# A change to a kernel

A Trainium2 kernel in Tile for eight cores. Each change is traced through the code before it is run; then its result is given, and at the end why.

## The inputs

From the reference program:

~~~python
D_MODEL = 1024
BATCH = 1
SEQ = 512
DEPTH = 2
N_EVEN = (DEPTH + 1) // 2
N_ODD = DEPTH // 2
A_HEADS = 8
A_HEAD_DIM = 64
IDX_HEADS = 4
IDX_DIM = 64
TOPK_MAX = 256
Q_BLOCK = 128
B_HEADS = 4
B_DK = 64
B_DV = 128
GLA_RANK = 16
GLA_TAU = 16.0
GLA_CHUNK = 64
C_WIDTH = D_MODEL
CONV_WIDTH = 31
REL_BUCKETS = 32
REL_MAX_EXACT = 16
REL_MAX_DIST = 128
EPS = 1e-6
A_W = A_HEADS * A_HEAD_DIM
B_KW = B_HEADS * B_DK
B_VW = B_HEADS * B_DV
EVEN_SPLIT = [A_W, A_W, A_W, A_W,
              IDX_HEADS * IDX_DIM, IDX_DIM, IDX_HEADS,
              B_KW, B_KW, B_VW, B_VW, GLA_RANK]
EVEN_COLS = int(sum(EVEN_SPLIT))
ODD_SPLIT = [C_WIDTH, C_WIDTH, C_WIDTH]
ODD_COLS = int(sum(ODD_SPLIT))
MIX_W = A_W + B_VW
kernel_name = "hybrid_dsa_gla_conformer_block"
_drawn_inputs = setup_float32
def setup_float32(seed: int = 0) -> dict:
    key = jax.random.key(0)
    ks = jax.random.split(key, 20)
    f32 = jnp.float32
    nrm = lambda k, shape, s: jax.random.normal(k, shape, f32) * s
    return {
        "x": nrm(ks[0], (BATCH, SEQ, D_MODEL), 1.0),
        "rel_bias": nrm(ks[1], (REL_BUCKETS, A_HEADS), 0.5),
        "norm_even": 1.0 + nrm(ks[2], (N_EVEN, D_MODEL), 0.02),
        "w_in_even": nrm(ks[3], (N_EVEN, D_MODEL, EVEN_COLS), D_MODEL ** -0.5),
        "w_gla_lr": nrm(ks[4], (N_EVEN, GLA_RANK, B_KW), GLA_RANK ** -0.5),
        "b_gla_lr": nrm(ks[5], (N_EVEN, B_KW), 0.1),
        "gla_norm": 1.0 + nrm(ks[6], (N_EVEN, B_DV), 0.02),
        "w_out_even": nrm(ks[7], (N_EVEN, MIX_W, D_MODEL), MIX_W ** -0.5),
        "norm_odd": 1.0 + nrm(ks[8], (N_ODD, D_MODEL), 0.02),
        "w_in_odd": nrm(ks[9], (N_ODD, D_MODEL, ODD_COLS), D_MODEL ** -0.5),
        "conv_w": nrm(ks[10], (N_ODD, CONV_WIDTH, C_WIDTH), CONV_WIDTH ** -0.5),
        "conv_b": nrm(ks[11], (N_ODD, C_WIDTH), 0.02),
        "conv_ln_g": 1.0 + nrm(ks[12], (N_ODD, C_WIDTH), 0.02),
        "conv_ln_b": nrm(ks[13], (N_ODD, C_WIDTH), 0.02),
        "w_out_odd": nrm(ks[14], (N_ODD, C_WIDTH, D_MODEL), C_WIDTH ** -0.5),
        "norm_f": 1.0 + nrm(ks[15], (D_MODEL,), 0.02),
    }
def setup_float32(seed=0):
    import zlib
    import numpy as np
    out = dict(_drawn_inputs(seed))
    spreads = {}
    factors = {'norm_even': 2.949,
     'b_gla_lr': 2.97,
     'gla_norm': 6.568,
     'norm_odd': 6.336,
     'conv_b': 4.409,
     'conv_ln_g': 7.643,
     'conv_ln_b': 8.0,
     'norm_f': 2.864}
    for name, (base, spread) in spreads.items():
        noise = np.random.default_rng([zlib.crc32(name.encode()), seed]).standard_normal(out[name].shape)
        drawn = base * np.exp(spread * noise) if base else spread * noise
        out[name] = __import__('jax').numpy.asarray(drawn.astype(out[name].dtype))
    for name, factor in factors.items():
        out[name] = (out[name] * factor).astype(out[name].dtype)
    return out
def setup_inputs():
    return {k: jnp.asarray(v).astype(jnp.bfloat16) for k, v in setup_float32(0).items()}
~~~

## The kernel

This version passes the check below.

~~~python
import math
from contextlib import ExitStack
import numpy as np
import ml_dtypes
from concourse import mybir
import concourse.bass as bass
BF = mybir.dt.bfloat16
F32 = mybir.dt.float32
I16 = mybir.dt.int16
AF = mybir.ActivationFunctionType
OP = mybir.AluOpType
AX = mybir.AxisListType
ALL = ("core_a", "core_b", "hbm")
GRP = [list(range(8))]
EPS = 1e-6
NEG = -30000.0
def input_shard_spec():
    return {
        "x": (None, ALL, None),
        "conv_w": (None, None, ALL),
        "conv_b": (None, ALL),
    }
def _bucket(d):
    if d < 16:
        return d
    v = np.float32(np.log(np.float32(d) / np.float32(16))) / np.float32(math.log(8.0)) * np.float32(16)
    return min(16 + int(np.float32(v)), 31)
def _consts():
    cb = np.zeros((128, 448), np.float32)
    i2 = np.concatenate([np.eye(64), np.eye(64)], 1)
    cb[:64, 0:128] = i2
    cb[64:, 128:256] = i2
    for j in range(2):
        cb[64 * j : 64 * j + 64, 256:320] = np.arange(64)[:, None] <= np.arange(64)[None, :]
        cb[64 * j : 64 * j + 64, 320 + 64 * j : 384 + 64 * j] = np.eye(64)[::-1]
    oh = np.zeros((33, 1024), np.float32)
    for u in range(1024):
        d = 511 - u
        oh[32 if d < 0 else _bucket(d), u] = 1.0
    tab = np.zeros((8, 16), np.float32)
    for c in range(8):
        tab[c, :8] = np.arange(8) < c
        tab[c, 8] = 64 * c
        tab[c, 9] = 64 * c - 320
    b16 = lambda a: a.astype(ml_dtypes.bfloat16)
    return b16(cb), b16(oh), tab
def kernel(tc, ins, outs):
    nc = tc.nc
    V, S, G, T = nc.vector, nc.scalar, nc.gpsimd, nc.tensor
    out = outs[0]
    cb_np, oh_np, tab_np = _consts()
    cb_d = nc.inline_tensor(cb_np, name="kc_bf")
    oh_d = nc.inline_tensor(oh_np, name="kc_oh")
    tab_d = nc.inline_tensor(tab_np, name="kc_tab")
    rdram = nc.dram_tensor("relbias_tab", [8, 1024], BF)
    ET = mybir.EngineType
    def gated(inst, dep):
        tc.add_manual_dep(inst.ins, dep.name, mybir.DependencyInfo(mybir.DependencyClass.Sync, mybir.DependencyReason.DATA), reason="queue order")
    with tc.sbuf_pool(name="sb", bufs=1) as P, tc.sbuf_pool(name="sw", bufs=4) as PW, tc.psum_pool(name="psl", bufs=4) as PL, tc.psum_pool(
        name="psa", bufs=4
    ) as PA, tc.manual_schedule(engines={ET.PE, ET.SP, ET.Activation, ET.DVE, ET.Pool}), ExitStack() as es:
        TAGS = {"junk0": "jk", "junk1": "jk", "junk2": "jk"}
        for a, b in (
            ("xg", "thg"),
            ("xh", "tht"),
            ("rl0", "dc"),
            ("rl1", "dg_"),
            ("bias", "nn"),
            ("cp", "sc"),
            ("oh", "x1"),
            ("rsb", "pay"),
            ("xl", "hn1"),
            ("az", "ln"),
            ("ez", "thl"),
            ("lz", "sl_"),
            ("nz", "xf"),
        ):
            TAGS[a] = TAGS[b] = "sh_" + a
        def st(shape, dt, name):
            if name in ("wk", "wv", "wq", "wqk", "wvb", "wga"):
                return PW.tile(shape, dt, name=name, tag="w8")
            return P.tile(shape, dt, name=name, tag=TAGS.get(name, name))
        def ps(shape, name, dt=F32):
            return PA.tile(shape, dt, name=name, tag="ps")
        def psl(shape, name, dt=F32):
            return PL.tile(shape, dt, name=name, tag="psl")
        kiA = st([64, 8, 64], F32, "kiA")
        kTA = st([128, 8, 256], BF, "kTA")
        vA = st([128, 4, 512], BF, "vA")
        kvA = st([128, 8, 260], BF, "kvA")
        h1A = st([128, 8, 512], BF, "h1A")
        rec = st([128, 8, 128], BF, "rec")
        yA = st([128, 8, 512], BF, "yA")
        RX = dict(kiA=kiA, kTA=kTA, vA=vA, kvA=kvA, h1A=h1A, rec=rec, yA=yA)
        cc = es.enter_context(tc.collective(replica_groups=GRP, shared_outs=[t[:] for t in RX.values()], sems=len(RX)))
        SEM = dict(zip(RX, cc.sems))
        mhalf = st([128, 1], F32, "mhalf")
        V.memset(mhalf[:], -0.5)
        warm = st([128, 1], F32, "warm")
        S.activation(warm[:], mhalf[:], AF.Exp)
        x2 = st([128, 512], BF, "x2")
        nc.sync.dma_start(out=x2[0:64, :], in_=ins["x"][0, :, 0:512])
        S.dma_start(out=x2[64:128, :], in_=ins["x"][0, :, 512:1024])
        vecg = st([8, 128], BF, "vecg")
        S.dma_start(out=vecg[:], in_=ins["norm_even"][0].rearrange("(k p) -> k p", p=128))
        we = ins["w_in_even"][0].rearrange("(k p) n -> p k n", p=128)
        wkw = st([128, 8, 68], BF, "wkw")
        nc.sync.dma_start(out=wkw[:], in_=we[:, :, 2304:2372])
        wqi = st([128, 8, 256], BF, "wqi")
        nc.sync.dma_start(out=wqi[:], in_=we[:, :, 2048:2304])
        cb = st([128, 448], BF, "cb")
        S.dma_start(out=cb[:], in_=cb_d[:, :])
        wglr = st([17, 256], BF, "wglr")
        S.dma_start(out=wglr[0:16, :], in_=ins["w_gla_lr"][0])
        S.dma_start(out=wglr[16:17, :], in_=ins["b_gla_lr"][0:1, :])
        dif = st([128, 256], F32, "dif")
        G.iota(dif[:], [[1, 256]], base=0, channel_multiplier=-1, allow_small_or_imprecise_dtypes=True)
        tb = st([128, 256], F32, "tb")
        for u in range(2):
            sl = slice(64 * u, 64 * u + 64)
            G.iota(tb[sl, :], [[1, 256]], base=1 + 256 * u, channel_multiplier=0, allow_small_or_imprecise_dtypes=True)
        G.tensor_scalar(tb[:], tb[:], -(2.0 ** -110), None, OP.mult)
        idt = st([128, 128], BF, "idt")
        wz = st([128, 512], BF, "wz")
        V.memset(wz[:], 0.0)
        V.tensor_scalar(idt[:], dif[:, 0:128], 0.0, None, OP.is_equal)
        ident = idt[:]
        id32 = st([128, 128], F32, "id32")
        V.tensor_scalar(id32[:], dif[:, 0:128], 0.0, None, OP.is_equal)
        pairm = st([128, 2, 64], F32, "pairm")
        V.tensor_tensor(
            pairm[:], id32[:, 0:64].unsqueeze(1).to_broadcast([128, 2, 64]), id32[:, 64:128].unsqueeze(1).to_broadcast([128, 2, 64]), OP.add
        )
        ones32 = st([64, 128], F32, "ones32")
        V.memset(ones32[:], 1.0)
        def spin(n, name):
            p_ = ps([128, 512], "spin" + name)
            for i in range(n):
                T.matmul(p_[:], lhsT=wz[:, 0:128], rhs=wz[:], start=True, stop=True)
        spin(6, "0")
        pid = nc.sync.partition_id()
        tab = st([128, 16], F32, "tab")
        nc.sync.dma_start(out=tab[:], in_=tab_d[bass.ds(pid, 1), :].to_broadcast([128, 16]))
        relb = st([33, 8], BF, "relb")
        V.memset(relb[32:33, :], NEG)
        G.dma_start(out=relb[0:32, :], in_=ins["rel_bias"][:, :])
        oh = st([33, 1024], BF, "oh")
        G.dma_start(out=oh[:], in_=oh_d[:, :])
        i2l = cb[:, 0:128]
        i2u = cb[:, 128:256]
        tri = cb[:, 256:320]
        rev = cb[:, 320:448]
        ones_k = st([128, 128], BF, "ones_k")
        V.memset(ones_k[:], 1.0 / 1024.0)
        def rms_scale(ss, name):
            pt = ps([128, 1], name + "_ps")
            T.matmul(pt[:], lhsT=pairm[:].rearrange("p a t -> p (a t)"), rhs=ss[:], start=True, stop=True)
            ms = st([128, 1], F32, name + "_ms")
            V.tensor_scalar(ms[:], pt[:], 1.0 / 1024.0, EPS, OP.mult, OP.add)
            r = st([128, 1], F32, name + "_r")
            G.tensor_tensor(r[:], ms[:], mhalf[:], OP.pow)
            return r
        def col_bcast(col, n, name):
            d = st([n, n], F32, name + "_d")
            V.tensor_scalar(d[:], id32[0:n, 0:n], col, None, OP.mult)
            pt = ps([128, n], name + "_p")
            T.matmul(pt[:], lhsT=ones32[0:n, :], rhs=d[:], start=True, stop=True)
            return pt
        def gcol(v, base):
            return v[:, base : base + 8].rearrange("p (nh j) -> p j nh", nh=2).unsqueeze(3).to_broadcast([128, 4, 2, 64])
        junk0 = st([128, 512], BF, "junk0")
        ss0 = st([128, 1], F32, "ss0")
        S.activation(junk0[:], x2[:], AF.Square, accum_out=ss0[:])
        pt0 = ps([128, 4, 128], "pt0", BF)
        for j in range(4):
            T.transpose(pt0[:, j, :], x2[:, 128 * j : 128 * j + 128], ident)
        pv = ps([128, 8], "pv", BF)
        T.transpose(pv[:], vecg[:], ident[0:8, 0:8])
        vg = st([128, 8], F32, "vg")
        V.tensor_copy(vg[:], pv[:])
        xg = st([128, 4, 2, 64], F32, "xg")
        V.tensor_tensor(xg[:], pt0[:].rearrange("p j (nh t) -> p j nh t", nh=2), gcol(vg, 0), OP.mult)
        r0 = rms_scale(ss0, "r0")
        spin(3, "a")
        xh = st([128, 4, 2, 64], BF, "xh")
        S.copy(xh[:], xg[:])
        xl = st([128, 4, 2, 64], BF, "xl")
        V.tensor_tensor(xl[:], xg[:], xh[:], OP.subtract)
        pr0 = col_bcast(r0[0:64, :], 64, "r0b")
        rbc = st([128, 64], F32, "rbc")
        S.copy(rbc[:], pr0[:])
        def hk(k):
            return hT[:, k % 4, k // 4, :]
        def proj_T(dst_ps, w, c0, m):
            for k in range(8):
                T.matmul(dst_ps, lhsT=w[:, k, c0 : c0 + m], rhs=hk(k), start=(k == 0), stop=(k == 7))
        def xparts():
            for a, xt in enumerate((xh, xl)):
                for k in range(8):
                    yield a * 8 + k, k, xt[:, k % 4, k // 4, :]
        pki = ps([64, 64], "pki")
        for i, k, xk in xparts():
            T.matmul(pki[:], lhsT=wkw[:, k, 0:64], rhs=xk, start=(i == 0), stop=(i == 15))
        kiT = st([64, 64], F32, "kiT")
        t_ki = V.tensor_tensor(kiT[:], pki[:], rbc[0:64, :], OP.mult).ins
        cc.remote_dma_broadcast_einops(kiA[:], kiT[:], remote_sem=SEM["kiA"], repeat="R p f -> S p R f")
        cc.wait_inc(SEM["kiA"], 16, acquire=[kiA[:]])
        hT = st([128, 4, 2, 64], BF, "hT")
        G.tensor_tensor(
            hT[:].rearrange("p j n t -> p (j n) t"), xg[:].rearrange("p j n t -> p (j n) t"), rbc[:].unsqueeze(1).to_broadcast([128, 8, 64]), OP.mult
        )
        cp = st([128, 256], F32, "cp")
        for u in range(2):
            sl = slice(64 * u, 64 * u + 64)
            V.tensor_scalar(cp[sl, :], dif[sl, :], tab[sl, 8 + u : 9 + u], -1.0e30, OP.is_gt, OP.mult)
        V.tensor_tensor(cp[:], cp[:], tb[:], OP.add)
        pqi = ps([64, 4, 64], "pqi")
        for h in range(4):
            for i, k, xk in xparts():
                T.matmul(pqi[:, h, :], lhsT=wqi[:, k, 64 * h : 64 * h + 64], rhs=xk, start=(i == 0), stop=(i == 15))
        qiT = st([64, 4, 64], F32, "qiT")
        S.copy(qiT[:], pqi[:])
        pw = ps([128, 4], "pw")
        for j in range(2):
            for i, k, xk in xparts():
                T.matmul(pw[64 * j : 64 * j + 64, :], lhsT=xk, rhs=wkw[:, k, 64:68], start=(i == 0), stop=(i == 15))
        wcol = st([128, 4], F32, "wcol")
        V.tensor_copy(wcol[:], pw[:])
        wd = st([128, 2, 64], F32, "wd")
        for pr in range(2):
            for j in range(2):
                sl = slice(64 * j, 64 * j + 64)
                V.tensor_scalar(wd[sl, pr, :], ident[sl, 64 * j : 64 * j + 64], wcol[sl, 2 * pr + j : 2 * pr + j + 1], None, OP.mult)
        def wload(name, c0, dep=None):
            w = st([128, 8, 512], BF, name)
            d = nc.sync.dma_start(out=w[:], in_=we[:, :, c0 : c0 + 512])
            if dep is not None:
                gated(d, dep)
            return w
        wgb = st([128, 8, 528], BF, "wgb")
        nc.sync.dma_start(out=wgb[:], in_=we[:, :, 3396:3924])
        wqk = wload("wqk", 2372, t_ki)
        wvb = wload("wvb", 2884)
        wk = wload("wk", 512)
        kif = kiA[:].rearrange("p r t -> p (r t)")
        pscore = ps([128, 256], "pscore")
        T.matmul(pscore[:], lhsT=id32[:], rhs=cp[:], start=True, stop=False, skip_group_check=True)
        rl = []
        for pr in range(2):
            psc = ps([128, 512], f"psc{pr}")
            T.matmul(psc[:], lhsT=qiT[:, 2 * pr : 2 * pr + 2, :].rearrange("p h t -> p (h t)"), rhs=kif, start=True, stop=True)
            r = st([128, 512], F32, f"rl{pr}")
            if pr == 0:
                S.activation(r[:], psc[:], AF.Relu)
            else:
                V.tensor_scalar(r[:], psc[:], 0.0, None, OP.max)
            rl.append(r)
        for pr in range(2):
            for u in range(2):
                T.matmul(
                    pscore[64 * u : 64 * u + 64, :],
                    lhsT=wd[:, pr, :],
                    rhs=rl[pr][:, 256 * u : 256 * u + 256],
                    start=False,
                    stop=(pr == 1),
                    skip_group_check=True,
                )
        work = st([128, 256], F32, "work")
        sc = st([128, 256], F32, "sc")
        srt = st([128, 16, 8], F32, "srt")
        for b in range(16):
            srct = pscore if b == 0 else work
            V.max(srt[:, b, :], srct[:])
            if b == 0:
                S.copy(sc[:], pscore[:])
            if b < 15:
                V.match_replace(out=work[:], in_to_replace=srt[:, b, :], in_values=srct[:], imm_value=-3.0e38)
        srf = srt[:].rearrange("p b e -> p (b e)")
        swp = st([128, 128], F32, "swp")
        V.tensor_copy(swp[0:64, :], srf[64:128, ::-1])
        V.tensor_copy(swp[64:128, :], srf[0:64, ::-1])
        top = st([128, 128], F32, "top")
        V.tensor_tensor(top[:], srf, swp[:], OP.max)
        thr = st([128, 1], F32, "thr")
        V.tensor_reduce(thr[:], top[:], AX.X, OP.min)
        pen = st([128, 256], BF, "pen")
        V.tensor_scalar(pen[:], sc[:], thr[:], NEG, OP.is_lt, OP.mult)
        tri32 = st([64, 64], F32, "tri32")
        G.tensor_scalar(tri32[:], tri[0:64, :], -1.0, None, OP.mult)
        lrT = st([17, 64], BF, "lrT")
        G.memset(lrT[:], 1.0)
        sf = [st([128, 2, 16], F32, f"sf{i}") for i in range(4)]
        for t in sf:
            G.memset(t[:], 0.0)
        plr = ps([16, 64], "plr")
        proj_T(plr[:], wgb, 512, 16)
        S.copy(lrT[0:16, :], plr[:])
        pz = ps([64, 256], "pz")
        T.matmul(pz[:], lhsT=lrT[:], rhs=wglr[:], start=True, stop=True)
        az = st([64, 256], F32, "az")
        S.activation(az[:], pz[:], AF.Abs)
        ez = st([64, 256], F32, "ez")
        S.activation(ez[:], az[:], AF.Exp, scale=-1.0)
        nz = st([64, 256], F32, "nz")
        S.activation(nz[:], pz[:], AF.Relu, scale=-1.0)
        lz = st([64, 256], F32, "lz")
        S.activation(lz[:], ez[:], AF.Ln, bias=1.0)
        la = st([64, 256], F32, "la")
        G.tensor_tensor(la[:], nz[:], lz[:], OP.add)
        pqk = ps([128, 4, 64], "pqk")
        for i in (2, 3, 0, 1):
            proj_T(pqk[:, i, :], wqk, 128 * i, 128)
        qkb = st([128, 4, 64], F32, "qkb")
        S.copy(qkb[:, 2:4], pqk[:, 2:4])
        S.mul(qkb[:, 0:2], pqk[:, 0:2], 0.125)
        pvb = ps([128, 512], "pvb")
        for k in range(8):
            for j in range(2):
                T.matmul(pvb[64 * j : 64 * j + 64, :], lhsT=hk(k), rhs=wvb[:, k, :], start=(k == 0), stop=(k == 7))
        pbc = ps([128, 2, 64], "pbc")
        for hp in range(2):
            T.matmul(pbc[:, hp, :], lhsT=la[:, 128 * hp : 128 * hp + 128], rhs=tri32[:], start=True, stop=True)
        bc = st([128, 2, 2, 32], F32, "bc")
        S.copy(bc[:].rearrange("p a s t -> p a (s t)"), pbc[:])
        dm = st([128, 2, 2, 32], F32, "dm")
        ref = bc[:, :, :, 15:16]
        G.tensor_tensor(dm[:], bc[:], ref.to_broadcast([128, 2, 2, 32]), OP.subtract)
        dmc = st([128, 2, 2, 32], F32, "dmc")
        G.tensor_scalar(dmc[:], dm[:], 640.0, -640.0, OP.min, OP.max)
        e2 = st([128, 2, 2, 32], F32, "e2")
        S.activation(e2[:], dmc[:], AF.Exp, scale=-1.0 / 16)
        fin = st([128, 3, 2, 2], F32, "fin")
        refs = bc[:, :, :, 15]
        G.tensor_copy(fin[:, 0], refs)
        G.tensor_tensor(fin[:, 1], bc[:, :, 1, 31:32].to_broadcast([128, 2, 2]), refs, OP.subtract)
        G.tensor_tensor(fin[:, 2], bc[:, :, 1, 15:16].to_broadcast([128, 2, 2]), refs, OP.subtract)
        fex = st([128, 3, 2, 2], F32, "fex")
        S.activation(fex[:], fin[:], AF.Exp, scale=1.0 / 16)
        vb = st([128, 512], BF, "vb")
        S.copy(vb[:], pvb[:])
        q1 = st([128, 2, 2, 32], BF, "q1")
        k1 = st([128, 2, 2, 32], BF, "k1")
        fl = lambda t: t[:].rearrange("p a s t -> p (a s t)")
        G.tensor_tensor(fl(k1), qkb[:, 2:4].rearrange("p a t -> p (a t)"), fl(e2), OP.mult)
        q2 = st([128, 2, 2, 32], BF, "q2")
        k2 = st([128, 2, 2, 32], BF, "k2")
        kB = st([128, 2, 2, 32], BF, "kB")
        def fbc(i):
            return fex[:, i].unsqueeze(3).to_broadcast([128, 2, 2, 32])
        G.tensor_tensor(k2[:], k1[:], fbc(1), OP.mult)
        pgb = ps([128, 256], "pgb")
        for k in range(8):
            for hp in range(2):
                T.matmul(pgb[64 * hp : 64 * hp + 64, :], lhsT=hk(k), rhs=wgb[:, k, 256 * hp : 256 * hp + 256], start=(k == 0), stop=(k == 7))
        rsb = st([8, 1024], BF, "rsb")
        for n2 in range(2):
            pr8 = ps([8, 512], f"pr8{n2}")
            T.matmul(pr8[:], lhsT=relb[:], rhs=oh[:, 512 * n2 : 512 * n2 + 512], start=True, stop=True)
            S.copy(rsb[:, 512 * n2 : 512 * n2 + 512], pr8[:])
        nc.sync.dma_start(out=rdram[:, :], in_=rsb[:])
        bias = st([128, 4, 512], BF, "bias")
        for j in range(2):
            src = bass.AP(rdram, pid * (-64) + (448 + 1024 * j), [[1, 64], [2048, 4], [1, 512]])
            nc.sync.dma_start(out=bias[64 * j : 64 * j + 64], in_=src)
        wq = wload("wq", 0)
        pkt = ps([64, 2, 128], "pkt", BF)
        for hp in range(2):
            T.transpose(pkt[:, hp, :], k2[:, hp].rearrange("p s t -> p (s t)"), ident)
        kk = st([64, 2, 128], BF, "kk")
        S.copy(kk[:], pkt[:])
        pkv = ps([128, 2, 128], "pkv")
        for hp in range(2):
            for j in range(2):
                h = 2 * hp + j
                T.matmul(pkv[64 * j : 64 * j + 64, hp, :], lhsT=kk[:, hp, 64 * j : 64 * j + 64], rhs=vb[0:64, 128 * h : 128 * h + 128], start=True, stop=True)
        kvs = st([128, 260], BF, "kvs")
        G.tensor_copy(kvs[:, 256:258], bc[:, :, 1, 31])
        G.tensor_tensor(kvs[:, 258:260], bc[:, :, 1, 31], kvs[:, 256:258], OP.subtract)
        t_kv = S.copy(kvs[:, 0:256], pkv[:].rearrange("p a e -> p (a e)")).ins
        cc.remote_dma_broadcast_einops(kvA[:], kvs[:], remote_sem=SEM["kvA"], repeat="R p f -> S p R f")
        cc.wait_inc(SEM["kvA"], 16, acquire=[kvA[:]])
        e1 = st([128, 2, 2, 32], F32, "e1")
        S.activation(e1[:], dmc[:], AF.Exp, scale=1.0 / 16)
        pk = ps([128, 4, 64], "pk")
        for hp in range(4):
            proj_T(pk[:, hp, :], wk, 128 * hp, 128)
        kT = st([128, 4, 64], BF, "kT")
        t_k = S.copy(kT[:], pk[:]).ins
        cc.remote_dma_broadcast_einops(kTA[:], kT[:].rearrange("p h t -> p (h t)"), remote_sem=SEM["kTA"], repeat="R p f -> S p R f")
        cc.wait_inc(SEM["kTA"], 16, acquire=[kTA[:]])
        wv = wload("wv", 1024, t_k)
        vec = st([57, 128], BF, "vec")
        nc.sync.dma_start(out=vec[0:8, :], in_=ins["norm_odd"][0].rearrange("(k p) -> k p", p=128))
        nc.sync.dma_start(out=vec[8:16, :], in_=ins["conv_ln_g"][0].rearrange("(k p) -> k p", p=128))
        nc.sync.dma_start(out=vec[16:24, :], in_=ins["conv_ln_b"][0].rearrange("(k p) -> k p", p=128))
        nc.sync.dma_start(out=vec[24:25, :], in_=ins["gla_norm"][0:1, :])
        nc.sync.dma_start(out=vec[25:26, :], in_=ins["conv_b"][0:1, :])
        nc.sync.dma_start(out=vec[26:57, :], in_=ins["conv_w"][0])
        nf = st([128, 512], BF, "nf")
        for nh in range(2):
            nc.sync.dma_start(
                out=nf[64 * nh : 64 * nh + 64, :],
                in_=ins["norm_f"][nh * 512 : nh * 512 + 512].unsqueeze(0).to_broadcast([64, 512]),
            )
        wga = wload("wga", 1536)
        G.tensor_tensor(fl(q1), qkb[:, 0:2].rearrange("p a t -> p (a t)"), fl(e1), OP.mult)
        G.tensor_tensor(kB[:], k1[:], fbc(2), OP.mult)
        G.tensor_tensor(q2[:], q1[:], fbc(0), OP.mult)
        thb = st([128, 256], F32, "thb")
        S.activation(thb[:], pgb[:], AF.Tanh, scale=0.5)
        gbs = st([128, 256], F32, "gbs")
        S.copy(gbs[:], pgb[:])
        gb1 = st([128, 256], F32, "gb1")
        S.activation(gb1[:], thb[:], AF.Identity, bias=1.0)
        pat = ps([128, 2, 64], "pat")
        for hp in range(2):
            for j in range(2):
                sl = slice(64 * j, 64 * j + 64)
                T.matmul(pat[sl, hp, 0:32], lhsT=k1[sl, hp].rearrange("p s t -> p (s t)"), rhs=q1[sl, hp, 0, :], start=True, stop=True)
                T.matmul(pat[sl, hp, 32:64], lhsT=kB[sl, hp].rearrange("p s t -> p (s t)"), rhs=q1[sl, hp, 1, :], start=True, stop=True)
        at = st([128, 2, 64], BF, "at")
        at0 = st([128, 2, 64], BF, "at0")
        S.copy(at0[:], pat[:])
        G.tensor_tensor(at[:], at0[:], tri.unsqueeze(1).to_broadcast([128, 2, 64]), OP.mult)
        mskb = tab[:, 0:8].unsqueeze(1).to_broadcast([128, 2, 8])
        bla = st([128, 2, 8], F32, "bla")
        kvt = kvA[:, :, 256:260].rearrange("p m (i a) -> p i a m", i=2)
        G.tensor_tensor(bla[:], kvt[:, 0], kvt[:, 1], OP.add)
        G.tensor_tensor(sf[0][:, :, 0:7], bla[:, :, 1:8], mskb[:, :, 1:8], OP.mult)
        for i, d in enumerate((1, 2, 4)):
            G.tensor_tensor(sf[i + 1][:, :, 0:8], sf[i][:, :, 0:8], sf[i][:, :, d : d + 8], OP.add)
        wex = st([128, 2, 8], F32, "wex")
        S.activation(wex[:], sf[3][:, :, 0:8], AF.Exp, scale=1.0 / 16)
        wm = st([128, 8, 2], F32, "wm")
        G.tensor_tensor(wm[:].rearrange("p m a -> p a m"), wex[:], mskb, OP.mult)
        qw = st([128, 8, 2, 64], BF, "qw")
        G.tensor_tensor(
            qw[:],
            q2[:].rearrange("p a s t -> p a (s t)").unsqueeze(1).to_broadcast([128, 8, 2, 64]),
            wm[:].unsqueeze(3).to_broadcast([128, 8, 2, 64]),
            OP.mult,
        )
        gb2 = st([128, 256], F32, "gb2")
        G.tensor_tensor(gb2[:], gb1[:], gbs[:], OP.mult)
        pq = ps([128, 4, 64], "pq")
        for hp in range(4):
            proj_T(pq[:, hp, :], wq, 128 * hp, 128)
        qT = st([128, 4, 64], BF, "qT")
        S.mul(qT[:], pq[:], 0.125)
        lg = []
        for hp in range(4):
            pl = psl([128, 512], f"lg{hp}")
            T.matmul(pl[:], lhsT=rev, rhs=bias[:, hp, :], start=True, stop=False, skip_group_check=True)
            for j in range(2):
                sl = slice(64 * j, 64 * j + 64)
                T.matmul(
                    pl[sl, :],
                    lhsT=qT[sl, hp, :],
                    rhs=kTA[sl, :, 64 * hp : 64 * hp + 64],
                    start=False,
                    stop=False,
                    skip_group_check=True,
                )
            lg.append(pl)
        pobs = [ps([128, 128], f"pob{j}") for j in range(2)]
        for m in range(-1, 8):
            for h in range(4):
                hp, j = h // 2, h % 2
                sl = slice(64 * j, 64 * j + 64)
                po_ = pobs[j][64 * hp : 64 * hp + 64, :]
                if m < 0:
                    T.matmul(po_, lhsT=at[sl, hp, :], rhs=vb[sl, 128 * h : 128 * h + 128], start=True, stop=False)
                else:
                    T.matmul(po_, lhsT=qw[sl, m, hp, :], rhs=kvA[sl, m, 128 * hp : 128 * hp + 128], start=False, stop=(m == 7))
        sso = st([128, 2], F32, "sso")
        jo = st([128, 128], BF, "jo")
        for j in range(2):
            S.activation(jo[:], pobs[j][:], AF.Square, accum_out=sso[:, j : j + 1])
        mso = st([128, 2], F32, "mso")
        G.tensor_scalar(mso[:], sso[:], 1.0 / 128.0, EPS, OP.mult, OP.add)
        rso = st([128, 2], F32, "rso")
        G.tensor_tensor(rso[:], mso[:], mhalf[:].to_broadcast([128, 2]), OP.pow)
        pvv = ps([128, 256], "pvv")
        for k in range(8):
            for nh in range(2):
                T.matmul(pvv[64 * nh : 64 * nh + 64, :], lhsT=hk(k), rhs=wv[:, k, 256 * nh : 256 * nh + 256], start=(k == 0), stop=(k == 7))
        vo = st([64, 512], BF, "vo")
        S.copy(vo[:, 0:256], pvv[0:64, :])
        t_v = S.copy(vo[:, 256:512], pvv[64:128, :]).ins
        cc.remote_dma_broadcast_einops(vA[:], vo[:], remote_sem=SEM["vA"], repeat="R (q p) f -> S (R p) q f", sizes={"q": 4, "p": 16})
        cc.wait_inc(SEM["vA"], 16, acquire=[vA[:]])
        obn = st([128, 256], BF, "obn")
        for j in range(2):
            S.mul(obn[:, 128 * j : 128 * j + 128], pobs[j][:], rso[:, j : j + 1])
        ob = st([128, 256], BF, "ob")
        G.tensor_tensor(ob[:], gb2[:], obn[:], OP.mult)
        woe = st([128, 8, 1024], BF, "woe")
        for kh in (1, 0):
            d = nc.sync.dma_start(
                out=woe[:, 4 * kh : 4 * kh + 4], in_=ins["w_out_even"][0, 512 * kh : 512 * kh + 512].rearrange("(k p) n -> p k n", p=128)
            )
            gated(d, t_v)
        wodd = st([128, 3, 8, 128], BF, "wodd")
        wo_src = ins["w_in_odd"][0].rearrange("(k p) n -> p k n", p=128)
        for g3 in range(3):
            nc.sync.dma_start(out=wodd[:, g3], in_=wo_src[:, :, bass.ds(pid * 128 + g3 * 1024, 128)])
        pvt = ps([128, 57], "pvt", BF)
        T.transpose(pvt[:], vec[:], ident[0:57, 0:57])
        vt = st([128, 57], F32, "vt")
        S.copy(vt[:], pvt[:])
        gn2 = st([128, 1], F32, "gn2")
        G.tensor_scalar(gn2[:], vt[:, 24:25], 0.5, None, OP.mult)
        mix = st([128, 8, 64], BF, "mix")
        for hp in range(4):
            T.matmul(lg[hp][:, 0:256], lhsT=i2l, rhs=pen[:], start=False, stop=False, skip_group_check=True)
            T.matmul(lg[hp][:, 256:512], lhsT=i2u, rhs=pen[:], start=False, stop=True, skip_group_check=True)
        pga = ps([128, 4, 64], "pga")
        for hp in range(4):
            proj_T(pga[:, hp, :], wga, 128 * hp, 128)
        sm = st([128, 4], F32, "sm")
        p, ptp = [], []
        for hp in range(4):
            mx = st([128, 1], F32, f"mx{hp}")
            V.tensor_reduce(mx[:], lg[hp][:], AX.X, OP.max, negate=True)
            p_ = st([128, 4, 8, 16], BF, f"p{hp}")
            S.activation(p_[:], lg[hp][:].rearrange("p (r q s) -> p q r s", r=8, q=4), AF.Exp, bias=mx[:], accum_out=sm[:, hp : hp + 1])
            p.append(p_)
        tha = st([128, 4, 64], F32, "tha")
        S.activation(tha[:], pga[:], AF.Tanh, scale=0.5)
        pT = st([128, 4, 4, 128], BF, "pT")
        poa = ps([128, 4, 64], "poa")
        for hp in range(4):
            rs = st([128, 1], F32, f"rs{hp}")
            V.reciprocal(rs[:], sm[:, hp : hp + 1])
            dr = st([128, 128], BF, f"dr{hp}")
            V.tensor_scalar(dr[:], ident, rs[:], None, OP.mult)
            pt_ = psl([128, 4, 128], f"ptp{hp}")
            for q in range(4):
                T.matmul(pt_[:, q, :], lhsT=p[hp][:, q].rearrange("p r s -> p (r s)"), rhs=dr[:], start=True, stop=True)
            ptp.append(pt_)
            if hp == 1:
                V.tensor_copy(pT[:, 0], ptp[0][:])
        S.copy(pT[:, 1], ptp[1][:])
        V.tensor_copy(pT[:, 2], ptp[2][:])
        S.copy(pT[:, 3], ptp[3][:])
        sga = st([128, 4, 64], F32, "sga")
        V.scalar_tensor_tensor(
            sga[:].rearrange("p h t -> p (h t)"), tha[:].rearrange("p h t -> p (h t)"), 1.0, pga[:].rearrange("p h t -> p (h t)"), OP.add, OP.mult
        )
        pmb = ps([128, 2, 128], "pmb", BF)
        for j in range(2):
            T.transpose(pmb[:, j, :], ob[:, 128 * j : 128 * j + 128], ident)
        S.mul(mix[:, 4:8, :].rearrange("p (a j) t -> p j a t", a=2), pmb[:].rearrange("p j (a t) -> p j a t", a=2), gn2[:])
        px1 = ps([128, 512], "px1")
        def out0(ks):
            for k in ks:
                for nh in range(2):
                    T.matmul(
                        px1[64 * nh : 64 * nh + 64, :], lhsT=mix[:, k, :], rhs=woe[:, k, 512 * nh : 512 * nh + 512], start=(k == 4), stop=(k == 3)
                    )
        out0(range(4, 8))
        for hp in range(4):
            for j in range(2):
                h = 2 * hp + j
                for q in range(4):
                    T.matmul(
                        poa[64 * j : 64 * j + 64, hp, :],
                        lhsT=vA[:, q, 64 * h : 64 * h + 64],
                        rhs=pT[:, hp, q, 64 * j : 64 * j + 64],
                        start=(q == 0),
                        stop=(q == 3),
                    )
        V.scalar_tensor_tensor(mix[:, 0:4, :], poa[:], 0.5, sga[:], OP.mult, OP.mult)
        out0(range(0, 4))
        x1 = st([128, 512], F32, "x1")
        V.tensor_tensor(x1[:], px1[:], x2[:], OP.add)
        ss1 = st([128, 1], F32, "ss1")
        junk1 = st([128, 512], BF, "junk1")
        S.activation(junk1[:], x1[:], AF.Square, accum_out=ss1[:])
        r1 = rms_scale(ss1, "r1")
        hn1 = st([128, 512], BF, "hn1")
        V.tensor_scalar(hn1[:], x1[:], r1[:], None, OP.mult)
        pt1 = ps([128, 4, 128], "pt1", BF)
        for j in range(4):
            T.transpose(pt1[:, j, :], hn1[:, 128 * j : 128 * j + 128], ident)
        h1 = st([128, 4, 2, 64], BF, "h1")
        t_h1 = V.tensor_tensor(h1[:], pt1[:].rearrange("p j (nh t) -> p j nh t", nh=2), gcol(vt, 0), OP.mult).ins
        cc.remote_dma_broadcast_einops(h1A[:], h1[:].rearrange("p j n t -> p (j n t)"), remote_sem=SEM["h1A"], repeat="R p f -> S p R f")
        cc.wait_inc(SEM["h1A"], 16, acquire=[h1A[:]])
        dg = st([128, 31, 128], BF, "dg")
        wc2 = st([128, 31], F32, "wc2")
        G.tensor_scalar(wc2[:], vt[:, 26:57], 0.5, None, OP.mult)
        for i in range(31):
            S.mul(dg[:, i, :], ident, wc2[:, i : i + 1])
        upad = st([128, 30 + 512], BF, "upad")
        G.memset(upad[:, 0:30], 0.0)
        woo = st([128, 8, 1024], BF, "woo")
        d = nc.sync.dma_start(out=woo[:], in_=ins["w_out_odd"][0].rearrange("(k p) n -> p k n", p=128))
        gated(d, t_h1)
        spin(16, "2")
        pp = []
        for g3 in range(3):
            pg = psl([128, 512], f"pp{g3}")
            for k in range(8):
                kc = ((k % 4) * 2 + k // 4) * 64
                T.matmul(pg[:], lhsT=wodd[:, g3, k, :], rhs=h1A[:, :, kc : kc + 64], start=(k == 0), stop=(k == 7))
            pp.append(pg)
        thg = st([128, 512], F32, "thg")
        S.activation(thg[:], pp[1][:], AF.Tanh, scale=0.5)
        V.scalar_tensor_tensor(upad[:, 30:542], thg[:], 1.0, pp[0][:], OP.add, OP.mult)
        pay = st([128, 8, 2, 64], BF, "pay")
        tht = st([128, 512], F32, "tht")
        S.activation(tht[:], pp[2][:], AF.Tanh, scale=0.5)
        V.scalar_tensor_tensor(
            pay[:, :, 1, :], tht[:].rearrange("p (r t) -> p r t", r=8), 1.0, pp[2][:].rearrange("p (r t) -> p r t", r=8), OP.add, OP.mult
        )
        py = psl([128, 512], "py")
        for i in range(31):
            T.matmul(py[:], lhsT=dg[:, i, :], rhs=upad[:, i : i + 512], start=(i == 0), stop=(i == 30))
        S.activation(pay[:, :, 0, :], py[:].rearrange("p (r t) -> p r t", r=8), AF.Identity, bias=vt[:, 25:26])
        cc.remote_dma_broadcast_einops(rec[:], pay[:].rearrange("p r a t -> p r (a t)"), remote_sem=SEM["rec"], rearrange="R p S f -> S p R f")
        cc.wait_inc(SEM["rec"], 16, acquire=[rec[:]])
        pmu = ps([128, 64], "pmu")
        for k in range(8):
            T.matmul(pmu[:], lhsT=ones_k[:], rhs=rec[:, k, 0:64], start=(k == 0), stop=(k == 7))
        dc = st([128, 8, 64], F32, "dc")
        V.tensor_tensor(dc[:], rec[:, :, 0:64], pmu[:].unsqueeze(1).to_broadcast([128, 8, 64]), OP.subtract)
        dsq = st([128, 8, 64], BF, "dsq")
        S.activation(dsq[:], dc[:], AF.Square)
        pva = ps([64, 1], "pva")
        for k in range(8):
            T.matmul(pva[:], lhsT=dsq[:, k, :], rhs=ones_k[:, 0:1], start=(k == 0), stop=(k == 7))
        rv = st([64, 1], F32, "rv")
        va = st([64, 1], F32, "va")
        V.tensor_scalar(va[:], pva[:], EPS, None, OP.add)
        G.tensor_tensor(rv[:], va[:], mhalf[0:64, :], OP.pow)
        dg_ = st([128, 8, 64], F32, "dg_")
        V.tensor_tensor(dg_[:], dc[:], vt[:, 8:16].unsqueeze(2).to_broadcast([128, 8, 64]), OP.mult)
        prv = col_bcast(rv[:], 64, "rvb")
        nn = st([128, 8, 64], F32, "nn")
        V.tensor_tensor(nn[:], dg_[:], prv[:].unsqueeze(1).to_broadcast([128, 8, 64]), OP.mult)
        ln = st([128, 8, 64], F32, "ln")
        V.tensor_tensor(ln[:], nn[:], vt[:, 16:24].unsqueeze(2).to_broadcast([128, 8, 64]), OP.add)
        thl = st([128, 8, 64], F32, "thl")
        S.activation(thl[:], ln[:], AF.Tanh, scale=0.5)
        sl_ = st([128, 8, 64], F32, "sl_")
        G.tensor_tensor(sl_[:], ln[:], rec[:, :, 64:128], OP.mult)
        f = st([128, 8, 64], BF, "f")
        V.scalar_tensor_tensor(f[:], thl[:], 1.0, sl_[:], OP.add, OP.mult)
        px2 = ps([128, 512], "px2")
        for k in range(8):
            for nh in range(2):
                T.matmul(px2[64 * nh : 64 * nh + 64, :], lhsT=f[:, k, :], rhs=woo[:, k, 512 * nh : 512 * nh + 512], start=(k == 0), stop=(k == 7))
        xf = st([128, 512], F32, "xf")
        V.scalar_tensor_tensor(xf[:], px2[:], 0.25, x1[:], OP.mult, OP.add)
        ss2 = st([128, 1], F32, "ss2")
        junk2 = st([128, 512], BF, "junk2")
        S.activation(junk2[:], xf[:], AF.Square, accum_out=ss2[:])
        r2 = rms_scale(ss2, "r2")
        yo = st([128, 512], BF, "yo")
        V.scalar_tensor_tensor(yo[:], xf[:], r2[:], nf[:], OP.mult, OP.mult)
        cc.remote_dma_broadcast_einops(yA[:], yo[:], remote_sem=SEM["yA"], repeat="R p f -> S p R f")
        cc.wait_inc(SEM["yA"], 16, acquire=[yA[:]])
        ov = out[0].rearrange("(r t) (n c) -> n t r c", r=8, n=2)
        for nh in range(2):
            (nc.sync if nh == 0 else S).dma_start(out=ov[nh], in_=yA[64 * nh : 64 * nh + 64])
~~~

## The check

Each version is built for the chip and then run in the instruction-level simulator with its race detector on. The run must end, and the outputs must be finite and agree with the reference within bounds. A version can fail by a data race, a semaphore race, a deadlock, NaN or inf, wrong values, a read of memory that it has not written, or a refusal by the build. The simulator fills memory that was never written with NaN and refuses most reads of bytes that still belong to an earlier tile. Tile gives a tile its slot at its first write; tiles of one tag take their slots in the order in which the code first writes them, while other ready work may be reordered; a deadlock over slots is found when the kernel is built.

## Change 1, to the kernel above

~~~diff
--- before.py
+++ after.py
@@ -26,13 +26,21 @@
     v = np.float32(np.log(np.float32(d) / np.float32(16))) / np.float32(math.log(8.0)) * np.float32(16)
     return min(16 + int(np.float32(v)), 31)
 def _consts():
-    cb = np.zeros((128, 448), np.float32)
+    cb = np.zeros((128, 520), np.float32)
     i2 = np.concatenate([np.eye(64), np.eye(64)], 1)
     cb[:64, 0:128] = i2
     cb[64:, 128:256] = i2
     for j in range(2):
         cb[64 * j : 64 * j + 64, 256:320] = np.arange(64)[:, None] <= np.arange(64)[None, :]
         cb[64 * j : 64 * j + 64, 320 + 64 * j : 384 + 64 * j] = np.eye(64)[::-1]
+    le = lambda t: -(np.arange(64)[:, None] <= np.asarray(t)[None, :]).astype(np.float32)
+    t = np.arange(64)
+    mid = np.array([15, 47])
+    cb[:64, 448:512] = le(t) - le(mid[t // 32])
+    cb[:64, 512:514] = le(mid)
+    cb[:64, 514:516] = le([63, 63]) - le(mid)
+    cb[:64, 516:518] = le([47, 47]) - le(mid)
+    cb[:64, 518:519] = le([63])
     oh = np.zeros((33, 1024), np.float32)
     for u in range(1024):
         d = 511 - u
@@ -96,8 +104,7 @@
         SEM = dict(zip(RX, cc.sems))
         mhalf = st([128, 1], F32, "mhalf")
         V.memset(mhalf[:], -0.5)
-        warm = st([128, 1], F32, "warm")
-        S.activation(warm[:], mhalf[:], AF.Exp)
+        S.preload_act_table_set("natural_log_exp_and_others")
         x2 = st([128, 512], BF, "x2")
         nc.sync.dma_start(out=x2[0:64, :], in_=ins["x"][0, :, 0:512])
         S.dma_start(out=x2[64:128, :], in_=ins["x"][0, :, 512:1024])
@@ -108,7 +115,7 @@
         nc.sync.dma_start(out=wkw[:], in_=we[:, :, 2304:2372])
         wqi = st([128, 8, 256], BF, "wqi")
         nc.sync.dma_start(out=wqi[:], in_=we[:, :, 2048:2304])
-        cb = st([128, 448], BF, "cb")
+        cb = st([128, 520], BF, "cb")
         S.dma_start(out=cb[:], in_=cb_d[:, :])
         wglr = st([17, 256], BF, "wglr")
         S.dma_start(out=wglr[0:16, :], in_=ins["w_gla_lr"][0])
@@ -150,6 +157,7 @@
         i2u = cb[:, 128:256]
         tri = cb[:, 256:320]
         rev = cb[:, 320:448]
+        cum = cb[0:64, 448:519]
         ones_k = st([128, 128], BF, "ones_k")
         V.memset(ones_k[:], 1.0 / 1024.0)
         def rms_scale(ss, name):
@@ -174,6 +182,7 @@
         pt0 = ps([128, 4, 128], "pt0", BF)
         for j in range(4):
             T.transpose(pt0[:, j, :], x2[:, 128 * j : 128 * j + 128], ident)
+        spin(1, "z")
         pv = ps([128, 8], "pv", BF)
         T.transpose(pv[:], vecg[:], ident[0:8, 0:8])
         vg = st([128, 8], F32, "vg")
@@ -224,6 +233,11 @@
         for j in range(2):
             for i, k, xk in xparts():
                 T.matmul(pw[64 * j : 64 * j + 64, :], lhsT=xk, rhs=wkw[:, k, 64:68], start=(i == 0), stop=(i == 15))
+        rsb = st([8, 1024], BF, "rsb")
+        for n2 in range(2):
+            pr8 = ps([8, 512], f"pr8{n2}")
+            T.matmul(pr8[:], lhsT=relb[:], rhs=oh[:, 512 * n2 : 512 * n2 + 512], start=True, stop=True)
+            S.copy(rsb[:, 512 * n2 : 512 * n2 + 512], pr8[:])
         wcol = st([128, 4], F32, "wcol")
         V.tensor_copy(wcol[:], pw[:])
         wd = st([128, 2, 64], F32, "wd")
@@ -242,6 +256,12 @@
         wqk = wload("wqk", 2372, t_ki)
         wvb = wload("wvb", 2884)
         wk = wload("wk", 512)
+        nc.sync.dma_start(out=rdram[:, :], in_=rsb[:])
+        wq = wload("wq", 0)
+        bias = st([128, 4, 512], BF, "bias")
+        for j in range(2):
+            src = bass.AP(rdram, pid * (-64) + (448 + 1024 * j), [[1, 64], [2048, 4], [1, 512]])
+            nc.sync.dma_start(out=bias[64 * j : 64 * j + 64], in_=src)
         kif = kiA[:].rearrange("p r t -> p (r t)")
         pscore = ps([128, 256], "pscore")
         T.matmul(pscore[:], lhsT=id32[:], rhs=cp[:], start=True, stop=False, skip_group_check=True)
@@ -271,8 +291,6 @@
         for b in range(16):
             srct = pscore if b == 0 else work
             V.max(srt[:, b, :], srct[:])
-            if b == 0:
-                S.copy(sc[:], pscore[:])
             if b < 15:
                 V.match_replace(out=work[:], in_to_replace=srt[:, b, :], in_values=srct[:], imm_value=-3.0e38)
         srf = srt[:].rearrange("p b e -> p (b e)")
@@ -285,8 +303,8 @@
         V.tensor_reduce(thr[:], top[:], AX.X, OP.min)
         pen = st([128, 256], BF, "pen")
         V.tensor_scalar(pen[:], sc[:], thr[:], NEG, OP.is_lt, OP.mult)
-        tri32 = st([64, 64], F32, "tri32")
-        G.tensor_scalar(tri32[:], tri[0:64, :], -1.0, None, OP.mult)
+        cum32 = st([64, 71], F32, "cum32")
+        G.tensor_copy(cum32[:], cum)
         lrT = st([17, 64], BF, "lrT")
         G.memset(lrT[:], 1.0)
         sf = [st([128, 2, 16], F32, f"sf{i}") for i in range(4)]
@@ -303,44 +321,39 @@
         S.activation(ez[:], az[:], AF.Exp, scale=-1.0)
         nz = st([64, 256], F32, "nz")
         S.activation(nz[:], pz[:], AF.Relu, scale=-1.0)
+        S.copy(sc[:], pscore[:])
         lz = st([64, 256], F32, "lz")
         S.activation(lz[:], ez[:], AF.Ln, bias=1.0)
-        la = st([64, 256], F32, "la")
-        G.tensor_tensor(la[:], nz[:], lz[:], OP.add)
         pqk = ps([128, 4, 64], "pqk")
         for i in (2, 3, 0, 1):
             proj_T(pqk[:, i, :], wqk, 128 * i, 128)
         qkb = st([128, 4, 64], F32, "qkb")
         S.copy(qkb[:, 2:4], pqk[:, 2:4])
         S.mul(qkb[:, 0:2], pqk[:, 0:2], 0.125)
+        pbc = ps([128, 2, 71], "pbc")
+        for hp in range(2):
+            for z, zt in enumerate((nz, lz)):
+                T.matmul(pbc[:, hp, :], lhsT=zt[:, 128 * hp : 128 * hp + 128], rhs=cum32[:], start=(z == 0), stop=(z == 1))
+        dm = st([128, 2, 64], F32, "dm")
+        S.copy(dm[:], pbc[:, :, 0:64])
+        dmk = st([128, 2, 64], F32, "dmk")
+        G.tensor_scalar(dmk[:], dm[:], -640.0, None, OP.max)
+        dmq = st([128, 2, 64], F32, "dmq")
+        fex = st([128, 3, 2, 2], F32, "fex")
+        S.activation(fex[:].rearrange("p i a s -> p a i s"), pbc[:, :, 64:70].rearrange("p a (i s) -> p a i s", i=3), AF.Exp, scale=1.0 / 16)
+        bl = st([128, 2], F32, "bl")
+        S.copy(bl[:], pbc[:, :, 70])
+        e2 = st([128, 2, 2, 32], F32, "e2")
+        fl = lambda t: t[:].rearrange("p a s t -> p (a s t)")
+        S.activation(fl(e2), dmk[:].rearrange("p a t -> p (a t)"), AF.Exp, scale=-1.0 / 16)
         pvb = ps([128, 512], "pvb")
         for k in range(8):
             for j in range(2):
                 T.matmul(pvb[64 * j : 64 * j + 64, :], lhsT=hk(k), rhs=wvb[:, k, :], start=(k == 0), stop=(k == 7))
-        pbc = ps([128, 2, 64], "pbc")
-        for hp in range(2):
-            T.matmul(pbc[:, hp, :], lhsT=la[:, 128 * hp : 128 * hp + 128], rhs=tri32[:], start=True, stop=True)
-        bc = st([128, 2, 2, 32], F32, "bc")
-        S.copy(bc[:].rearrange("p a s t -> p a (s t)"), pbc[:])
-        dm = st([128, 2, 2, 32], F32, "dm")
-        ref = bc[:, :, :, 15:16]
-        G.tensor_tensor(dm[:], bc[:], ref.to_broadcast([128, 2, 2, 32]), OP.subtract)
-        dmc = st([128, 2, 2, 32], F32, "dmc")
-        G.tensor_scalar(dmc[:], dm[:], 640.0, -640.0, OP.min, OP.max)
-        e2 = st([128, 2, 2, 32], F32, "e2")
-        S.activation(e2[:], dmc[:], AF.Exp, scale=-1.0 / 16)
-        fin = st([128, 3, 2, 2], F32, "fin")
-        refs = bc[:, :, :, 15]
-        G.tensor_copy(fin[:, 0], refs)
-        G.tensor_tensor(fin[:, 1], bc[:, :, 1, 31:32].to_broadcast([128, 2, 2]), refs, OP.subtract)
-        G.tensor_tensor(fin[:, 2], bc[:, :, 1, 15:16].to_broadcast([128, 2, 2]), refs, OP.subtract)
-        fex = st([128, 3, 2, 2], F32, "fex")
-        S.activation(fex[:], fin[:], AF.Exp, scale=1.0 / 16)
         vb = st([128, 512], BF, "vb")
         S.copy(vb[:], pvb[:])
         q1 = st([128, 2, 2, 32], BF, "q1")
         k1 = st([128, 2, 2, 32], BF, "k1")
-        fl = lambda t: t[:].rearrange("p a s t -> p (a s t)")
         G.tensor_tensor(fl(k1), qkb[:, 2:4].rearrange("p a t -> p (a t)"), fl(e2), OP.mult)
         q2 = st([128, 2, 2, 32], BF, "q2")
         k2 = st([128, 2, 2, 32], BF, "k2")
@@ -352,17 +365,6 @@
         for k in range(8):
             for hp in range(2):
                 T.matmul(pgb[64 * hp : 64 * hp + 64, :], lhsT=hk(k), rhs=wgb[:, k, 256 * hp : 256 * hp + 256], start=(k == 0), stop=(k == 7))
-        rsb = st([8, 1024], BF, "rsb")
-        for n2 in range(2):
-            pr8 = ps([8, 512], f"pr8{n2}")
-            T.matmul(pr8[:], lhsT=relb[:], rhs=oh[:, 512 * n2 : 512 * n2 + 512], start=True, stop=True)
-            S.copy(rsb[:, 512 * n2 : 512 * n2 + 512], pr8[:])
-        nc.sync.dma_start(out=rdram[:, :], in_=rsb[:])
-        bias = st([128, 4, 512], BF, "bias")
-        for j in range(2):
-            src = bass.AP(rdram, pid * (-64) + (448 + 1024 * j), [[1, 64], [2048, 4], [1, 512]])
-            nc.sync.dma_start(out=bias[64 * j : 64 * j + 64], in_=src)
-        wq = wload("wq", 0)
         pkt = ps([64, 2, 128], "pkt", BF)
         for hp in range(2):
             T.transpose(pkt[:, hp, :], k2[:, hp].rearrange("p s t -> p (s t)"), ident)
@@ -374,13 +376,15 @@
                 h = 2 * hp + j
                 T.matmul(pkv[64 * j : 64 * j + 64, hp, :], lhsT=kk[:, hp, 64 * j : 64 * j + 64], rhs=vb[0:64, 128 * h : 128 * h + 128], start=True, stop=True)
         kvs = st([128, 260], BF, "kvs")
-        G.tensor_copy(kvs[:, 256:258], bc[:, :, 1, 31])
-        G.tensor_tensor(kvs[:, 258:260], bc[:, :, 1, 31], kvs[:, 256:258], OP.subtract)
+        G.tensor_copy(kvs[:, 256:258], bl[:])
+        G.tensor_tensor(kvs[:, 258:260], bl[:], kvs[:, 256:258], OP.subtract)
+        G.tensor_scalar(dmq[:], dm[:], 640.0, None, OP.min)
         t_kv = S.copy(kvs[:, 0:256], pkv[:].rearrange("p a e -> p (a e)")).ins
         cc.remote_dma_broadcast_einops(kvA[:], kvs[:], remote_sem=SEM["kvA"], repeat="R p f -> S p R f")
         cc.wait_inc(SEM["kvA"], 16, acquire=[kvA[:]])
         e1 = st([128, 2, 2, 32], F32, "e1")
-        S.activation(e1[:], dmc[:], AF.Exp, scale=1.0 / 16)
+        S.activation(fl(e1), dmq[:].rearrange("p a t -> p (a t)"), AF.Exp, scale=1.0 / 16)
+        S.preload_act_table_set("exp_and_others")
         pk = ps([128, 4, 64], "pk")
         for hp in range(4):
             proj_T(pk[:, hp, :], wk, 128 * hp, 128)
~~~

### Trace

1. The diff, hunk by hunk.
 - `_consts`: `cb` grows to 520 columns; columns 448:519 are filled on rows 0:64.
 - `warm` and its Exp go; `S.preload_act_table_set("natural_log_exp_and_others")` arrives.
 - Tile `cb` becomes [128, 520]; `cum = cb[0:64, 448:519]`.
 - `spin(1, "z")`: one more tile of PSUM tag `ps` (4 slots).
 - `rsb`, `pr80`, `pr81` move up behind `pw`; `rsb` shares its tag with `pay`.
 - The `rdram` write, `wq` and `bias` move up on the SP queue, with `wq` before `bias`.
 - `S.copy(sc[:], pscore[:])` leaves the top-k loop; it reappears after `nz`. `sc` shares tag `sh_cp` with `cp`.
 - `tri32` becomes `cum32` [64, 71].
 - `la`, `bc`, `fin`, `dmc` go; `pbc` becomes [128, 2, 71]; `dm`, `dmk`, `dmq`, `fex`, `bl`, `e2` are derived from it.
 - The old `rsb`/`bias`/`wq` block goes. `kvs` reads `bl`; `dmq` is written on GpSimd; `e1` reads `dmq`; a second table preload follows.

2. Constants. `-(…).astype(np.float32)` converts first and negates after, so `le(t)` is -1 where s <= t. Columns 448:512 give b_t minus b_15 for t < 32 and minus b_47 after. Relative to `cum`, 64:66 hold b_15 and b_47, 66:68 hold b_63 minus each, 68:70 hold b_47 minus each, and 70 holds b_63. These match the old `refs`, `fin[:, 1]`, `fin[:, 2]` and `bc[:, :, 1, 31]`. All entries are 0 or ±1, exact in bf16. The width 519 - 448 = 71 equals `cum32`'s. This closes.

3. Are the `pbc` sums sound? For each `hp`, z=0 starts with `nz` and z=1 stops with `lz`; `hp`=1 opens only after `hp`=0 has stopped. The Trainium skill's PSUM page says that `first_mm` clears bits over the bank and not data, so the second start leaves the first result intact. The row is 2*71*4 = 568 bytes, inside one 2 KiB bank. `nz` + `lz` is the old `la` by linearity. Closed.

4. Readers of `pbc`. `dm`, `fex` and `bl` are all read on ScalarE, which may read PSUM; the GpSimd operations then take `dm` and `bl` from SBUF. The `fex` view [128, 2, 3, 2] matches `pbc[:, :, 64:70]` split into i=3, s=2. `bl` is [128, 2] against `pbc[:, :, 70]`. `fl` is defined before `fl(e2)`. Each clamp limits the side where its own exponential could overflow: `dmk` >= -640 with scale -1/16, and `dmq` <= 640 with +1/16, each giving at most exp(40). The removed sides only let tiny factors go nearer zero. `dmq` is written before `e1` reads it. Closed.

5. PSUM slots. From `pki` on, the first writes run `pki`, `pqi`, `pw`, `pr80`, `pr81`, `pscore`, `psc0`, `psc1`, `plr`, `pz`, `pqk`, `pbc`, `pvb`, `pgb`. Could PE stall for ever? `pr81` needs `pki` freed by `t_ki`; `pscore` needs `pqi` freed by `qiT`; `psc0` needs `wcol`; `psc1` needs the first `rsb` copy; `plr` the second. All those readers precede in their queues. `pz` can take the slot freed by `rl0`, `pqk` the one freed by `rl1`, `pbc` the one freed by the `lrT` copy, and `pvb` the one freed by `az` and `nz`. `spin(1, "z")` is a write with no reader and frees itself. No cycle appears here.

6. SP queue and `w8`. First writes stay `wqk`, `wvb`, `wk`, `wq`, `wv`, `wga`; four slots take the first four. The `rdram` write waits for the `rsb` copies, which need `relb`, `oh` and work that stands before them in the code. Could `bias` read `rdram` before the write lands? The DMA page states that the same queue does not order two DMAs, so a tracked dependency is required. The write names `rdram[:, :]` and both reads are built on the same `rdram` and come later in the code, so the read-after-write stays visible to the dependency tracking; inserting `wq` between does not remove it. `rsb` still precedes `pay`, and `bias` precedes `nn`.

7. Table sets. Between the two preloads ScalarE uses Square, Copy, Relu, Abs, Exp, Ln and `S.mul`. The ScalarE page gives the first set both exp and ln, and names exp and tanh in `exp_and_others`, which the later Tanh and Exp need. Its partial lists do not name every filler function, though it says the compiler back end puts a load before each activation that needs one. What the builder call itself does is not printed.

8. The moved `sc` copy. Which lines touch `sc`, in the code order of the new version?
 - `sc = st([128, 256], F32, "sc")` reserves a name only; there is no write.
 - Loop trip b=0: `V.max(srt[:, 0, :], pscore)`, then `V.match_replace(out=work, in_values=pscore)`. The copy that stood between them is gone.
 - Trip b=7: max and match_replace on `work`. Trip b=15: `V.max` on `work` only. None of these writes `sc`.
 - `swp`, `top`, `thr` follow.
 - `V.tensor_scalar(pen[:], sc[:], thr[:], NEG, OP.is_lt, OP.mult)` reads `sc`.
 - Then `cum32`, `lrT`, `sf`, `plr`, `pz`, `az`, `ez`, `nz`.
 - Only then `S.copy(sc[:], pscore[:])`.

9. Does anything else write `sc` before `pen`? The removed line in the loop was the only earlier write. The slot-mate `cp` has a name of its own and was written by VectorE. So the read in `pen` stands before the first write of `sc`.

10. Could the order be rescued at run time, since ScalarE may reach the copy long before VectorE ends its sixteen trips? Dependencies follow the access history in traced order. At `pen` the history of `sc` holds no write, so no read-after-write edge can be made. The later copy sees `pen` as an earlier reader and gets a write-after-read edge, making it wait for `pen`. The hoped-for order is therefore reversed, not merely left open.

11. What does `pen` find? A tile gets its slot at its first write, and `sc` has had none. The shared slot last belonged to `cp`, which is another tile's data. Either `sc` has no bytes of its own or the bytes are `cp`'s. Both are a read of a tile never written. The values would also be wrong, since `cp` holds 0 or -1e30 plus tie-breaks and not the scores, but the illegal read comes first.

12. Remaining places. `kvs` reads `bl` after its copy. `cp` is last read by the `id32` matmul, so that slot could be handed over; this does not help `pen`.

13. Weighing. Constants, PSUM groups, slots and moved DMAs close; the preload calls rest on an unprinted builder. The `sc` fault holds on every schedule, because the only write comes after the only reader in the code. The forecast is a failure by reading an unwritten tile; a refusal or slot deadlock at build time is the lesser alternative form of the same fault.

Verdict before the run: it reads memory that it has not written, or goes out of bounds (chance of passing: 3 in 100).

### Result

The version read memory that it had not written, or went out of bounds.

~~~text
concourse.bass_interp.WorkerFailure: Worker process crashed during simulation: 1 (exit code 1), 2 (exit code 1), 3 (exit code 1), 4 (exit code 1), 6 (exit code 1), 7 (exit code 1), 8 (exit code 1)
Worker 1 raised RuntimeError: Attempt to read data for sbuf tensor sc_375 (id: 57) accessed memory that's potentially conflicting with
- cp_228 (line 90, id: 43)
(The other workers' errors are in this exception's `raised`, and on stderr.)
~~~

## Trying a fix

Steps 8 to 11 found this fault. In worker 1's message, `sc_375` (id 57) is the unwritten `sc` that `pen` reads; `cp_228` (line 90, id 43) is the slot-mate of step 11. Moving `pen` behind the copy keeps the copy's late ScalarE place.

~~~diff
--- before.py
+++ after.py
@@ -303,5 +303,4 @@
         V.tensor_reduce(thr[:], top[:], AX.X, OP.min)
         pen = st([128, 256], BF, "pen")
-        V.tensor_scalar(pen[:], sc[:], thr[:], NEG, OP.is_lt, OP.mult)
         cum32 = st([64, 71], F32, "cum32")
         G.tensor_copy(cum32[:], cum)
@@ -323,4 +322,5 @@
         S.activation(nz[:], pz[:], AF.Relu, scale=-1.0)
         S.copy(sc[:], pscore[:])
+        V.tensor_scalar(pen[:], sc[:], thr[:], NEG, OP.is_lt, OP.mult)
         lz = st([64, 256], F32, "lz")
         S.activation(lz[:], ez[:], AF.Ln, bias=1.0)
~~~

`sc` is now written before `pen` reads it, and its first write waits for `cp`'s last reader. No VectorE instruction stands between the two places, so both queues keep their order, and no tile or byte is added. The copy no longer waits for `pen`. The remaining risk is a fault hidden behind the early stop: `pscore` keeps its PSUM slot past `pz`, and the table preloads and the new sums have not been checked through to the outputs. Chance of passing: 88 in 100.

The patched version passed the check.

The run confirms that the patch cures the fault: the write of `sc` now stands before `pen` reads it, and the outputs pass, so nothing that the early stop hid fails the check. The patched version was not run on a chip. It keeps all of change 1 and gives up only the early place of `pen`, with no other VectorE instruction passed over. Putting the copy back into trip b=0 would undo the late copy.

## Why change 1 failed

Tile tracks dependencies in the order traced, so a read that stands before a tile's only write gets no edge from it. The rule that stops the run is the check's own: most reads of bytes that still belong to an earlier tile are refused, and the read of `sc` in `pen` is one of them. Before the change, the copy in trip b=0 stood ahead of `pen` and protected it.

No run on a chip is shown; by the code, `pen` there would compare `cp`'s mask values (about 0 or -1e30) with the threshold instead of the scores.

The trace in hindsight. The forecast was right, and steps 8 to 11 decided it. The message settles step 11's choice between no bytes and `cp`'s bytes, and step 13's lesser alternative of a build refusal: the program was built and reached the simulator.

Step 7 rests on an unprinted builder call and said so; the patched version leaves both preloads untouched and passes, so they pass the check there.

To carry over. When a change moves a tile's only write, find every reader in code order: a reader left before it gets no dependency, and on a shared tag it can meet an earlier tile's bytes.
